# A change to a kernel

A Trainium2 kernel in Tile for eight cores. Each change is traced through the code before it is run; then its result is given, and at the end why.

## The inputs

From the reference program:

~~~python
D_MODEL = 1024
BATCH = 1
SEQ = 1024
DEPTH = 1
HEAD_DIM = 64
DIFF_HEADS = 4
DIFF_WIDTH = DIFF_HEADS * 2 * HEAD_DIM
NSA_HEADS = 8
NSA_KV_HEADS = 2
NSA_GROUP = NSA_HEADS // NSA_KV_HEADS
NSA_WIDTH = NSA_HEADS * HEAD_DIM
NSA_KV_WIDTH = NSA_KV_HEADS * HEAD_DIM
CMP_BLOCK = 32
CMP_STRIDE = 16
CMP_HIDDEN = 128
SEL_BLOCK = 64
SEL_TOPN = 16
WINDOW = 512
N_GATES = 3 * NSA_HEADS
Q_BLOCK = 128
SEL_Q_BLOCK = 32
MIX_WIDTH = DIFF_WIDTH + NSA_WIDTH
D_FF = -(-8 * D_MODEL // (3 * 256)) * 256
N_ALIBI = DIFF_HEADS + NSA_HEADS
LN_EPS = 1e-5
RMS_EPS = 1e-5
NEG_INF = -1e30
DEEPNORM_ALPHA = (2.0 * DEPTH) ** 0.25
DEEPNORM_BETA = (8.0 * DEPTH) ** -0.25
OFF_DQ = 0
OFF_DK = OFF_DQ + DIFF_WIDTH
OFF_DV = OFF_DK + DIFF_WIDTH
OFF_NQ = OFF_DV + DIFF_WIDTH
OFF_CK = OFF_NQ + NSA_WIDTH
OFF_CV = OFF_CK + NSA_KV_WIDTH
OFF_SK = OFF_CV + NSA_KV_WIDTH
OFF_SV = OFF_SK + NSA_KV_WIDTH
OFF_WK = OFF_SV + NSA_KV_WIDTH
OFF_WV = OFF_WK + NSA_KV_WIDTH
N_IN = OFF_G + N_GATES
~~~

The reference program's inputs, by name, type and shape, before any split over the cores:

~~~text
x: bfloat16 [1, 1024, 1024]
w_in: bfloat16 [1, 1024, 2840]
diff_lq1: bfloat16 [1, 64]
diff_lk1: bfloat16 [1, 64]
diff_lq2: bfloat16 [1, 64]
diff_lk2: bfloat16 [1, 64]
diff_subln_g: bfloat16 [1, 128]
cmp_pe_k: bfloat16 [1, 32, 64]
cmp_w1_k: bfloat16 [1, 2048, 128]
cmp_w2_k: bfloat16 [1, 128, 64]
cmp_pe_v: bfloat16 [1, 32, 64]
cmp_w1_v: bfloat16 [1, 2048, 128]
cmp_w2_v: bfloat16 [1, 128, 64]
w_out: bfloat16 [1, 1024, 1024]
ln1_g: bfloat16 [1, 1024]
ln1_b: bfloat16 [1, 1024]
w_gate: bfloat16 [1, 1024, 2816]
w_up: bfloat16 [1, 1024, 2816]
w_down: bfloat16 [1, 2816, 1024]
ln2_g: bfloat16 [1, 1024]
ln2_b: bfloat16 [1, 1024]
~~~

## The kernel

This version passes the check below.

~~~python
import contextlib
import numpy as np
import ml_dtypes
import concourse.bass as bass
from concourse import mybir
from concourse.kernels.custom_comms.mesh import tile_mesh_alltoall_device
F32 = mybir.dt.float32
BF = mybir.dt.bfloat16
ACT = mybir.ActivationFunctionType
ALU = mybir.AluOpType
GROUPS = [list(range(8))]
ALPHA = 2.0 ** 0.25
NEG = float(np.float32(ml_dtypes.bfloat16(-1e30)))
DFF = 2816
OFF_DQ, OFF_DK, OFF_DV, OFF_NQ = 0, 512, 1024, 1536
OFF_CK, OFF_CV, OFF_SK, OFF_SV, OFF_WK, OFF_WV, OFF_G = 2048, 2176, 2304, 2432, 2560, 2688, 2816
def input_shard_spec():
    return {}
def _split3(a):
    a = a.astype(np.float64)
    out = []
    for _ in range(3):
        t = a.astype(ml_dtypes.bfloat16)
        out.append(t)
        a = a - t.astype(np.float64)
    return np.stack(out)
def _tables():
    slopes = (2.0 ** (-8.0 * (np.arange(12) + 1) / 12)).astype(np.float32).astype(np.float64)
    aux = np.ones((8, 2, 12, 1024), ml_dtypes.bfloat16)
    pos = np.arange(1024)
    for c in range(8):
        for k, sl in enumerate((slopes[c // 2], slopes[4 + c])):
            aux[c, k, 0:3] = _split3(-8 * sl * pos)
            aux[c, k, 9:12] = _split3(8 * sl * pos)
    n = np.arange(63)
    p, f = np.arange(128)[:, None], np.arange(128)[None, :]
    tri_a = np.where(f > p, NEG, 0.0)
    tri_c = np.where(f <= p, NEG, 0.0)
    eye = np.eye(128)
    cm = np.concatenate([eye, tri_a, tri_c], 1).astype(ml_dtypes.bfloat16)
    mc = np.where((16 * n + 31)[None, :] <= pos[:, None], 0.0, NEG)
    mc = mc.reshape(8, 128, 63).transpose(1, 0, 2).reshape(128, 504)
    ah = float(ml_dtypes.bfloat16(ALPHA))
    cm2 = np.concatenate([eye * ah, eye * (ALPHA - ah), mc], 1).astype(ml_dtypes.bfloat16)
    mcT = np.where((16 * n + 31)[:, None] <= pos[None, :], 0.0, -1e30).astype(ml_dtypes.bfloat16)
    return aux, cm, cm2, mcT
def kernel(tc, ins, outs):
    nc = tc.nc
    out = outs[0]
    PE, V, S, G, SP = nc.tensor, nc.vector, nc.scalar, nc.gpsimd, nc.sync
    aux_np, cm_np, cm2_np, mcT_np = _tables()
    aux_d = nc.inline_tensor(aux_np, name="tab_aux")
    cm_d = nc.inline_tensor(cm_np, name="tab_cm")
    cm2_d = nc.inline_tensor(cm2_np, name="tab_cm2")
    mcT_d = nc.inline_tensor(mcT_np, name="tab_mct")
    x, w_in = ins["x"], ins["w_in"]
    pid = nc.sync.partition_id()
    pid_v = nc.vector.partition_id()
    with contextlib.ExitStack() as es:
        cst = es.enter_context(tc.sbuf_pool(name="cst", bufs=1))
        p1s = contextlib.ExitStack()
        wk = p1s.enter_context(tc.sbuf_pool(name="a1", bufs=1))
        ps = es.enter_context(tc.psum_pool(name="ps", bufs=1))
        def big():
            return ps.tile([128, 1024], F32, name="big", tag="big", bufs=3)
        def sm(shape, dt=F32):
            return ps.tile(shape, dt, name="sm", tag="sm", bufs=2)
        chunks = [(c, min(512, DFF - c)) for c in range(0, DFF, 512)]
        wgu = [cst.tile([128, 2, 8, 512], BF, name="wgu%d" % i, tag="wgu%d" % i) for i in range(4)]
        w_o = cst.tile([128, 8, 1024], BF, name="w_o")
        cm = cst.tile([128, 384], BF, name="cm")
        ident, triA, triC = [cm[:, 128 * k:128 * k + 128] for k in range(3)]
        cm2 = cst.tile([128, 760], BF, name="cm2")
        alh, all_ = cm2[:, 0:128], cm2[:, 128:256]
        mc = cm2[:, 256:760].rearrange("p (i n) -> p i n", n=63)
        xo = cst.tile([128, 1024], BF, name="xo")
        subg = cst.tile([128, 1], BF, name="subg")
        lnc = cst.tile([128, 2, 8], BF, name="lnc")
        lam = cst.tile([128, 4], F32, name="lam")
        subgf = cst.tile([128, 1], F32, name="subgf")
        lncf = cst.tile([128, 2, 8], F32, name="lncf")
        mhalf = cst.tile([128, 8], F32, name="mhalf")
        snd_d = cst.tile([128, 8, 128], BF, name="snd_d")
        rcv_d = cst.tile([128, 8, 128], BF, name="rcv_d")
        snd_n = cst.tile([128, 8, 64], BF, name="snd_n")
        rcv_n = cst.tile([128, 8, 64], BF, name="rcv_n")
        xT = wk.tile([128, 8, 1024], BF, name="xT")
        wA = wk.tile([128, 8, 128], BF, name="wA")
        wB = wk.tile([128, 8, 128], BF, name="wB")
        wV = wk.tile([128, 8, 164], BF, name="wV")
        xs = [wk.tile([128, 4608], BF, name="x_sb", tag="PT", bufs=2)[:, 0:4096].rearrange("p (b d) -> p b d", b=4) for _ in range(2)]
        ksnd = wk.tile([64, 1024], BF, name="ksnd")
        vsnd = wk.tile([128, 8, 32], BF, name="vsnd")
        kall = wk.tile([64, 8, 1024], BF, name="kall")
        vall = wk.tile([128, 8, 8, 32], BF, name="vall")
        qD, kD = [wk.tile([128, 1024], BF, name=n) for n in ("qD", "kD")]
        dvx = wk.tile([128, 8, 129], BF, name="dvx")
        w1 = wk.tile([128, 2, 16, 128], BF, name="w1")
        w2 = wk.tile([128, 128], BF, name="w2")
        pe = wk.tile([32, 128], BF, name="pe")
        lqs = wk.tile([128, 4, 64], BF, name="lqs")
        ck2 = wk.tile([128, 2, 1024], BF, name="ck2")
        mcT = wk.tile([63, 1024], BF, name="mcT")
        qC, qN, kS, kW = [wk.tile([128, 1024], BF, name=n) for n in ("qC", "qN", "kS", "kW")]
        svx = wk.tile([128, 8, 65], BF, name="svx")
        wvx = wk.tile([128, 8, 65], BF, name="wvx")
        gt = wk.tile([128, 8, 3], F32, name="gt")
        xr = x[0, :, :].rearrange("(b p) d -> p b d", p=128)
        def ldx(b):
            SP.dma_start(out=xs[b // 4][:, b % 4:b % 4 + 2, :], in_=xr[:, b:b + 2, :])
        def ldw(dst, off, n):
            SP.dma_start(out=dst, in_=w_in[0, :, bass.ds(off, n)].rearrange("(k p) c -> p k c", p=128))
        grp, r, hd = pid // 4, pid % 4, pid // 2
        SP.dma_start(out=cm[:], in_=cm_d[:, :])
        ldx(0)
        ldx(2)
        ldw(wA[:, :, 0:64], pid * 64 + OFF_DQ, 64)
        ldw(wA[:, :, 64:128], pid * 64 + OFF_DK, 64)
        ldx(4)
        ldx(6)
        ldw(wB[:, :, 0:64], pid * 64 + OFF_NQ, 64)
        ldw(wB[:, :, 64:128], grp * 64 + r * 128 + (r // 3) * 128 + OFF_CK, 64)
        for t in (qD, kD, qN, kS, kW):
            V.memset(t[64:128, :], 0.0)
        for t, q0 in ((kD, 64), (kS, 64), (kW, 96)):
            G.memset(t[q0:q0 + 1, :], 1.0)
        G.memset(mhalf[:], -0.5)
        epsc = cst.tile([128, 1], F32, name="epsc")
        G.memset(epsc[:], 1e-5)
        G.memset(dvx[:, :, 128:129], 1.0)
        G.memset(svx[:, :, 64:65], 1.0)
        G.memset(wvx[:, :, 64:65], 1.0)
        for t, k, q in ((qD, 0, 0), (kD, 0, 6), (qN, 1, 0), (kS, 1, 6), (kW, 1, 6)):
            SP.dma_start(out=t[65:71, :], in_=aux_d[bass.ds(pid, 1), k, q:q + 6, :].rearrange("a r c -> (a r) c"))
        ldw(wV[:, :, 0:128], hd * 128 + OFF_DV, 128)
        ldw(wV[:, :, 128:160], grp * 64 + (r % 2) * 32 + (r // 2) * 256 + OFF_SV, 32)
        ldw(wV[:, :, 160:163], pid * 3 + OFF_G, 3)
        def ldcmp(k, nm):
            SP.dma_start(out=w2[:, 64 * k:64 * k + 64], in_=ins["cmp_w2_" + nm][0, :, :])
            SP.dma_start(out=pe[16 * k:16 * k + 16, :], in_=ins["cmp_pe_" + nm][0, :, :].rearrange("(c a) d -> c (a d)", a=2))
        ldcmp(0, "k")
        ldcmp(1, "v")
        SP.dma_start(out=w1[:, 0, :, :], in_=ins["cmp_w1_k"][0, :, :].rearrange("(c p) h -> p c h", p=128))
        SP.dma_start(out=cm2[:], in_=cm2_d[:, :])
        SP.dma_start(out=mcT[:], in_=mcT_d[:, :])
        SP.dma_start(out=xo[:], in_=x[0, bass.ds(pid * 128, 128), :])
        for k, nm in enumerate(("diff_lq1", "diff_lk1", "diff_lq2", "diff_lk2")):
            SP.dma_start(out=lqs[:, k, :], in_=ins[nm][0:1, :].to_broadcast([128, 64]))
        SP.dma_start(out=lnc[:, 0, :], in_=ins["ln1_g"][0, :].rearrange("(k p) -> p k", p=128))
        SP.dma_start(out=lnc[:, 1, :], in_=ins["ln1_b"][0, :].rearrange("(k p) -> p k", p=128))
        SP.dma_start(out=subg[:], in_=ins["diff_subln_g"][0, :].rearrange("(p a) -> p a", a=1))
        wor = ins["w_out"][0, :, :].rearrange("(k p) c -> p k c", p=128)
        wr = [ins[nm][0, :, :].rearrange("(k p) c -> p k c", p=128) for nm in ("w_gate", "w_up")]
        def gu(ci):
            c, n = chunks[ci]
            return [(wgu[ci][:, a, k:k + 4, 0:n], wr[a][:, k:k + 4, c:c + n]) for k in (0, 4) for a in range(2)]
        def first(ap):
            return ap[0:1, 0, 0:1]
        pieces = [(w1[:, 1, :, :], ins["cmp_w1_v"][0, :, :].rearrange("(c p) h -> p c h", p=128))]
        pieces += [(w_o[:, k:k + 2, :], wor[:, k:k + 2, :]) for k in range(0, 8, 2)]
        for ci in range(4):
            pieces += gu(ci)
        def feed(m):
            dst, src = pieces.pop(0)
            V.tensor_copy(first(dst), m[0:1, :])
            SP.dma_start(out=dst, in_=src)
        def xpose(b0):
            pt = big()[:].bitcast(BF).rearrange("p (b k t) -> p b k t", b=2, k=8)
            for b in (b0, b0 + 1):
                for k in range(8):
                    PE.transpose(pt[:, b - b0, k, :], xs[b // 4][:, b % 4, k * 128:(k + 1) * 128], ident)
                if b in (1, 3, 6):
                    S.copy(xT[:, :, b * 128:(b + 1) * 128], pt[:, b - b0, :, :])
                else:
                    V.tensor_copy(xT[:, :, b * 128:(b + 1) * 128], pt[:, b - b0, :, :])
        def projT(w, h, dsts):
            pt = big()
            for k in range(8):
                PE.matmul(pt[:, 0:512], lhsT=w[:, k, :], rhs=xT[:, k, h * 512:(h + 1) * 512], start=(k == 0), stop=(k == 7))
            for lo, dst, eng in dsts:
                o, i = dst[0:64, h * 512:(h + 1) * 512], pt[lo:lo + 64, 0:512]
                if eng == "v":
                    V.tensor_copy(o, i)
                else:
                    S.copy(o, i)
        def projV(b0, b1):
            pt = sm([128, 3, 163])
            for b in range(b0, b1):
                for k in range(8):
                    PE.matmul(pt[:, b - b0, :], lhsT=xT[:, k, b * 128:(b + 1) * 128], rhs=wV[:, k, 0:163], start=(k == 0), stop=(k == 7))
            m = b1 - b0
            V.tensor_copy(vsnd[:, b0:b1, :], pt[:, 0:m, 128:160])
            V.tensor_copy(dvx[:, b0:b1, 0:128], pt[:, 0:m, 0:128])
            S.activation(gt[:, b0:b1, :], pt[:, 0:m, 160:163], ACT.Exp, scale=-1.0)
        class Task:
            def __init__(s, qT, kT, mrow, i, win, PT, mcol):
                s.__dict__.update(locals())
                s.lo = max(0, i - 4) if win else 0
                s.n = (i - s.lo + 1) * 128
                s.far = win and i >= 4
            def p1(s):
                i, n = s.i, s.n
                q = s.qT[:, i * 128:(i + 1) * 128]
                sp = big()
                d = n - 128
                cuts = sorted({0, d, n} | ({128} if s.far else set()) | {c for c in range(0, n, 512)})
                for c, e in zip(cuts, cuts[1:]):
                    msk = triA if c == d else (triC if s.far and c == 0 else None)
                    PE.matmul(sp[:, c:e], lhsT=q, rhs=s.kT[:, s.lo * 128 + c:s.lo * 128 + e], start=True, stop=msk is None)
                    if msk is not None:
                        PE.matmul(sp[:, c:e], lhsT=ident, rhs=msk, start=False, stop=True)
                V.tensor_reduce(out=s.mcol, in_=sp[:, 0:n], axis=mybir.AxisListType.X, op=ALU.max, negate=True)
            def pm(s):
                mp = sm([128, 128])
                a, i = s.mrow, s.i
                PE.matmul(mp[a:a + 1, :], lhsT=s.mcol, rhs=ident, start=True, stop=True)
                S.copy(s.qT[a:a + 1, i * 128:(i + 1) * 128], mp[a:a + 1, :])
            def p2(s):
                i, n = s.i, s.n
                q = s.qT[:, i * 128:(i + 1) * 128]
                sp = big()
                for j in range(s.lo, i + 1):
                    o = sp[:, (j - s.lo) * 128:(j - s.lo + 1) * 128]
                    msk = triA if j == i else (triC if s.far and j == s.lo else None)
                    PE.matmul(o, lhsT=s.kT[:, j * 128:(j + 1) * 128], rhs=q, start=True, stop=msk is None)
                    if msk is not None:
                        PE.matmul(o, lhsT=msk, rhs=ident, start=False, stop=True)
                if s.PT is None:
                    s.PT = wk.tile([128, 1024], BF, name="pt", tag="pt", bufs=4)
                S.activation(s.PT[:, 0:n], sp[:, 0:n], ACT.Exp, scale=0.125)
            def pv(s, o, vx, dv):
                for j in range(s.lo, s.i + 1):
                    a = (j - s.lo) * 128
                    PE.matmul(o, lhsT=s.PT[:, a:a + 128], rhs=vx[:, j, 0:dv + 1], start=(j == s.lo), stop=(j == s.i))
        for b in (0, 2):
            xpose(b)
        projT(wA, 0, [(0, qD, "v"), (64, kD, "s")])
        for b in (4, 6):
            xpose(b)
        projT(wA, 1, [(0, qD, "v"), (64, kD, "s")])
        PTD = wk.tile([128, 4608], BF, name="PTD", tag="PT", bufs=2)
        mall = wk.tile([128, 3, 8], BF, name="mall")
        D, off = [], 0
        for i in range(8):
            D.append(Task(qD, kD, 64, i, False, PTD[:, off:off + (i + 1) * 128], mall[:, 0, i:i + 1]))
            off += (i + 1) * 128
        L = [Task(qN, kS, 64, i, False, None, mall[:, 1, i:i + 1]) for i in range(8)]
        W = [Task(qN, kW, 96, i, True, None, mall[:, 2, i:i + 1]) for i in range(8)]
        projT(wB, 0, [(64, ksnd, "v"), (0, qN, "s")])
        projT(wB, 1, [(64, ksnd, "v"), (0, qN, "s")])
        D[0].p1()
        D[1].p1()
        D[0].pm()
        D[1].pm()
        D[2].p1()
        projV(0, 3)
        D[0].p2()
        D[3].p1()
        D[2].pm()
        projV(3, 6)
        D[1].p2()
        D[3].pm()
        feed(D[3].mcol)
        D[4].p1()
        projV(6, 8)
        D[2].p2()
        with tc.collective(replica_groups=GROUPS, shared_outs=[kall[:], vall[:]], sems=2) as cc:
            i1 = cc.remote_dma_broadcast_einops(kall[:], ksnd[:], remote_sem=cc.sems[0], repeat="R p f -> S p R f")
            i2 = cc.remote_dma_broadcast_einops(vall[:].rearrange("p r b c -> p r (b c)"), vsnd[:].rearrange("p b c -> p (b c)"), remote_sem=cc.sems[1], repeat="R p f -> S p R f")
            cc.wait_inc(cc.sems[0], i1, acquire=[kall[:]])
            cc.wait_inc(cc.sems[1], i2, acquire=[vall[:]])
        G.tensor_copy(qC[0:64, :], qN[0:64, :])
        V.tensor_scalar(gt[:], gt[:], 1.0, None, op0=ALU.add)
        V.reciprocal(gt[:], gt[:])
        D[5].p1()
        for k in (4, 5, 6, 7):
            D[k].pm()
            D[k - 1].p2()
            if k + 2 < 8:
                D[k + 2].p1()
            if k >= 5:
                feed(D[k].mcol)
        gv = (pid_v // 4) * 4
        def share(dst, k, cut=0):
            V.tensor_copy(dst, kall[:, bass.ds(gv + k, 1), cut:1024].rearrange("p a t -> p (a t)"))
        share(kS[0:64, :], 2)
        share(kW[0:64, :], 3)
        for k in range(2):
            share(ck2[0:64, k, :], k)
            share(ck2[64:128, k, 0:1023], k, 1)
        rl = wk.tile([128, 8, 4], F32, name="rl")
        acc = wk.tile([128, 8, 64], F32, name="acc")
        def pvD(i):
            o = sm([128, 129])
            D[i].pv(o[:], dvx, 128)
            rr = rl[:, i, 0:1]
            V.reciprocal(rr, o[:, 128:129])
            V.tensor_scalar(snd_d[:, i, :], o[:, 0:128], rr, None, op0=ALU.mult)
        def pvN(i):
            o = sm([128, 2, 65])
            L[i].pv(o[:, 0, :], svx, 64)
            W[i].pv(o[:, 1, :], wvx, 64)
            rr = rl[:, i, 1:3]
            V.reciprocal(rr, o[:, :, 64])
            V.tensor_tensor(out=rr, in0=rr, in1=gt[:, i, 1:3], op=ALU.mult)
            V.scalar_tensor_tensor(out=acc[:, i, :], in0=o[:, 0, 0:64], scalar=rr[:, 0:1], in1=acc[:, i, :], op0=ALU.mult, op1=ALU.add)
            V.scalar_tensor_tensor(out=snd_n[:, i, :], in0=o[:, 1, 0:64], scalar=rr[:, 1:2], in1=acc[:, i, :], op0=ALU.mult, op1=ALU.add)
        st = {}
        def cmp_a():
            peT = wk.tile([128, 32], BF, name="peT")
            ptp = sm([128, 32], BF)
            PE.transpose(ptp[:], pe[:], ident[0:32, 0:32])
            V.tensor_copy(peT[:], ptp[:])
            hp = sm([128, 2, 64])
            for kv in range(2):
                cview = ck2[:, kv, :].rearrange("p (n l) -> p l n", l=16)
                for c in range(16):
                    l = 2 * c
                    PE.matmul(hp[:, kv, 0:63], lhsT=w1[:, kv, c, :], rhs=cview[:, l % 16, l // 16:l // 16 + 63], start=(c == 0), stop=(c == 15))
                for c in range(16):
                    PE.matmul(hp[:, kv, 63:64], lhsT=w1[:, kv, c, :], rhs=peT[:, 16 * kv + c:16 * kv + c + 1], start=(c == 0), stop=(c == 15))
            hs = wk.tile([128, 2, 64], F32, name="hs")
            V.tensor_copy(hs[:], hp[:])
            hx = wk.tile([128, 2, 63], F32, name="hx")
            V.tensor_tensor(out=hx[:], in0=hs[:, :, 0:63], in1=hs[:, :, 63:64].to_broadcast([128, 2, 63]), op=ALU.add)
            h2 = wk.tile([128, 2, 63], F32, name="h2")
            V.tensor_tensor(out=h2[:], in0=hx[:], in1=hx[:], op=ALU.mult)
            V.tensor_scalar(h2[:], h2[:], 0.044715, 1.0, op0=ALU.mult, op1=ALU.add)
            V.tensor_tensor(out=h2[:], in0=h2[:], in1=hx[:], op=ALU.mult)
            S.activation(h2[:], h2[:], ACT.Tanh, scale=float(np.sqrt(2.0 / np.pi)))
            V.tensor_scalar(h2[:], h2[:], 1.0, 0.5, op0=ALU.add, op1=ALU.mult)
            hh = wk.tile([128, 2, 63], BF, name="hh")
            V.tensor_tensor(out=hh[:], in0=h2[:], in1=hx[:], op=ALU.mult)
            st["hh"] = hh
        def cmp_b():
            hh = st["hh"]
            kcT = wk.tile([65, 63], BF, name="kcT")
            G.memset(kcT[64:65, :], 1.0)
            vc = wk.tile([63, 65], BF, name="vc")
            G.memset(vc[:, 64:65], 1.0)
            kp = sm([64, 2, 64])
            PE.matmul(kp[:, 0, 0:63], lhsT=w2[:, 0:64], rhs=hh[:, 0, :], start=True, stop=True)
            PE.matmul(kp[0:63, 1, :], lhsT=hh[:, 1, :], rhs=w2[:, 64:128], start=True, stop=True)
            V.tensor_copy(kcT[0:64, :], kp[:, 0, 0:63])
            V.tensor_copy(vc[:, 0:64], kp[0:63, 1, :])
            st["kcT"], st["vc"] = kcT, vc
            mC = wk.tile([128, 8], BF, name="mC")
            sp = sm([128, 8, 64])
            for i in range(8):
                PE.matmul(sp[:, i, 0:63], lhsT=ident, rhs=mc[:, i, :], start=True, stop=False)
                PE.matmul(sp[:, i, 0:63], lhsT=qC[0:64, i * 128:(i + 1) * 128], rhs=kcT[0:64, :], start=False, stop=True)
            V.tensor_reduce(out=mC[:], in_=sp[:, :, 0:63], axis=mybir.AxisListType.X, op=ALU.max, negate=True)
            st["mC"] = mC
        def cmp_c():
            mC, kcT, vc = st["mC"], st["kcT"], st["vc"]
            mp = big()
            for i in range(8):
                PE.matmul(mp[64:65, i * 128:(i + 1) * 128], lhsT=mC[:, i:i + 1], rhs=ident, start=True, stop=True)
            S.copy(qC[64:65, :], mp[64:65, :])
            PTc = wk.tile([63, 1024], BF, name="PTc")
            sp = big()
            for c in (0, 512):
                PE.matmul(sp[0:63, c:c + 512], lhsT=ident[0:63, 0:63], rhs=mcT[:, c:c + 512], start=True, stop=False)
                PE.matmul(sp[0:63, c:c + 512], lhsT=kcT[:], rhs=qC[0:65, c:c + 512], start=False, stop=True)
            S.activation(PTc[:], sp[0:63, :], ACT.Exp, scale=0.125)
            G.memset(PTc[:, 0:31], 0.0)
            st["PTc"] = PTc
        def cmp_d(i0):
            PTc, vc = st["PTc"], st["vc"]
            o = sm([128, 4, 65])
            for a in range(4):
                PE.matmul(o[:, a, :], lhsT=PTc[:, (i0 + a) * 128:(i0 + a + 1) * 128], rhs=vc[:], start=True, stop=True)
            rr = rl[:, i0:i0 + 4, 3:4]
            V.tensor_scalar(rr, o[:, :, 64:65], 1e-30, None, op0=ALU.max)
            V.reciprocal(rr, rr)
            V.tensor_tensor(out=rr, in0=rr, in1=gt[:, i0:i0 + 4, 0:1], op=ALU.mult)
            V.tensor_tensor(out=acc[:, i0:i0 + 4, :], in0=o[:, :, 0:64], in1=rr.to_broadcast([128, 4, 64]), op=ALU.mult)
        oT = cst.tile([128, 8, 128], BF, name="oT")
        def rms():
            lscr = wk.tile([128, 64], F32, name="lscr")
            for k in range(2):
                V.scalar_tensor_tensor(out=lscr[:], in0=lqs[:, 2 * k, :], scalar=1.0, in1=lqs[:, 2 * k + 1, :], op0=ALU.mult, op1=ALU.mult, accum_out=lam[:, k:k + 1])
            S.activation(lam[:, 0:2], lam[:, 0:2], ACT.Exp)
            V.tensor_tensor(out=lam[:, 2:3], in0=lam[:, 1:2], in1=lam[:, 0:1], op=ALU.subtract)
            V.tensor_scalar(lam[:, 3:4], lam[:, 2:3], -0.2, None, op0=ALU.add)
            V.tensor_scalar(subgf[:], subg[:], 0.8, None, op0=ALU.mult)
            V.tensor_copy(lncf[:], lnc[:])
            od = wk.tile([128, 4, 128], F32, name="od")
            rd = rcv_d[:].rearrange("p (h c) e -> p h c e", c=2)
            V.scalar_tensor_tensor(out=od[:], in0=rd[:, :, 1, :], scalar=lam[:, 3:4], in1=rd[:, :, 0, :], op0=ALU.mult, op1=ALU.add)
            ss = wk.tile([128, 4], F32, name="ss")
            sq = wk.tile([128, 128], F32, name="sq")
            for h in range(4):
                V.scalar_tensor_tensor(out=sq[:], in0=od[:, h, :], scalar=1.0, in1=od[:, h, :], op0=ALU.mult, op1=ALU.mult, accum_out=ss[:, h:h + 1])
            V.tensor_scalar(ss[:], ss[:], 1.0 / 128, 1e-5, op0=ALU.mult, op1=ALU.add)
            G.tensor_tensor(out=ss[:], in0=ss[:], in1=mhalf[:, 0:4], op=ALU.pow)
            odn = wk.tile([128, 4, 128], BF, name="odn")
            for h in range(4):
                V.tensor_scalar(odn[:, h, :], od[:, h, :], ss[:, h:h + 1], None, op0=ALU.mult)
            tp = sm([128, 4, 128], BF)
            for h in range(4):
                PE.transpose(tp[:, h, :], odn[:, h, :], ident)
            V.tensor_scalar(oT[:, 0:4, :], tp[:], subgf[:], None, op0=ALU.mult)
        seq = []
        for i in range(7, -1, -1):
            seq += [W[i], L[i]]
        for s in range(20):
            if s < 16:
                seq[s].p1()
            if s == 0:
                D[7].p2()
            if s < 8:
                pvD(s)
            if s == 7:
                tile_mesh_alltoall_device(tc, rcv_d[:], snd_d[:], replica_groups=GROUPS)
            if 1 <= s < 17:
                seq[s - 1].pm()
                if s <= 13:
                    feed(seq[s - 1].mcol)
            if s == 2:
                cmp_a()
            if s == 2:
                for dst, k in ((svx, 0), (wvx, 2)):
                    V.tensor_copy(dst[:, :, 0:64].rearrange("p b (a c) -> p b a c", a=2), vall[:, bass.ds(gv + k, 2), :, :].rearrange("p a b c -> p b a c"))
            if s == 3:
                cmp_b()
            if s == 4:
                cmp_c()
            if s == 5:
                cmp_d(0)
                cmp_d(4)
            if s == 14:
                rms()
            if 2 <= s < 18:
                seq[s - 2].p2()
            if s >= 5 and s % 2 == 1 and s - 5 < 16:
                pvN(7 - (s - 5) // 2)
        mix = big()
        for h in range(2):
            sl = slice(h * 512, (h + 1) * 512)
            PE.matmul(mix[:, sl], lhsT=alh, rhs=xo[:, sl], start=True, stop=False)
            PE.matmul(mix[:, sl], lhsT=all_, rhs=xo[:, sl], start=False, stop=False)
            for k in range(4):
                PE.matmul(mix[:, sl], lhsT=oT[:, k, :], rhs=w_o[:, k, sl], start=False, stop=False)
        tile_mesh_alltoall_device(tc, rcv_n[:], snd_n[:], replica_groups=GROUPS)
        dsq = cst.tile([128, 2], F32, name="dsq")
        S.activation(dsq[:, 0:1], mhalf[:, 0:1], ACT.Sqrt, scale=-1.0)
        for dst, src in pieces:
            G.tensor_copy(first(dst), snd_n[0:1, 0, 0:1])
            SP.dma_start(out=dst, in_=src)
        p1s.close()
        wk = es.enter_context(tc.sbuf_pool(name="a2", bufs=1, reuse_waits="tile"))
        wgu += [wk.tile([128, 2, 8, n], BF, name="wgu%d" % ci) for ci, n in ((4, 512), (5, 256))]
        w_d = [wk.tile([128, 4, 1024], BF, name="w_d%d" % i) for i in range(6)]
        lnr = wk.tile([128, 4, 1024], BF, name="lnr")
        for dst, src in gu(4):
            SP.dma_start(out=dst, in_=src)
        for k, nm in enumerate(("ln1_g", "ln1_b", "ln2_g", "ln2_b")):
            SP.dma_start(out=lnr[:, k, :], in_=ins[nm][0:1, :].to_broadcast([128, 1024]))
        wdr = ins["w_down"][0, :, :].rearrange("(k p) c -> p k c", p=128)
        def ldd(i):
            for k in range(4 * i, min(22, 4 * i + 4), 2):
                SP.dma_start(out=w_d[i][:, k % 4:k % 4 + 2, :], in_=wdr[:, k:k + 2, :])
        ldd(0)
        ldd(1)
        for dst, src in gu(5):
            SP.dma_start(out=dst, in_=src)
        for i in range(2, 6):
            ldd(i)
        tp = sm([128, 4, 128], BF)
        for h in range(4):
            PE.transpose(tp[:, h, :], rcv_n[:, 2 * h:2 * h + 2, :].rearrange("p a b -> p (a b)"), ident)
        V.tensor_copy(oT[:, 4:8, :], tp[:])
        st1 = wk.tile([128, 2, 6], F32, name="st1")
        for h in range(2):
            sl = slice(h * 512, (h + 1) * 512)
            for k in range(4, 8):
                PE.matmul(mix[:, sl], lhsT=oT[:, k, :], rhs=w_o[:, k, sl], start=False, stop=(k == 7))
            V.bn_stats(st1[:, h, :], mix[:, sl])
        def ln_finish(st, name):
            mv = wk.tile([128, 5], F32, name="mv" + name)
            V.bn_aggr(mv[:, 0:2], st[:].rearrange("p a b -> p (a b)"))
            S.activation(mv[:, 2:3], mv[:, 1:2], ACT.Sqrt, bias=epsc[:])
            V.reciprocal(mv[:, 3:4], mv[:, 2:3])
            V.scalar_tensor_tensor(out=mv[:, 4:5], in0=mv[:, 0:1], scalar=-1.0, in1=mv[:, 3:4], op0=ALU.mult, op1=ALU.mult)
            return mv, mv[:, 4:5]
        mv1, nmr1 = ln_finish(st1, "1")
        xn = wk.tile([128, 1024], BF, name="xn")
        x1T = wk.tile([128, 8, 128], BF, name="x1T")
        for q in range(4):
            sl = slice(q * 256, (q + 1) * 256)
            if q % 2 == 0:
                V.tensor_scalar(xn[:, sl], mix[:, sl], mv1[:, 0:1], mv1[:, 3:4], op0=ALU.subtract, op1=ALU.mult)
            else:
                S.activation(xn[:, sl], mix[:, sl], ACT.Identity, bias=nmr1, scale=mv1[:, 3:4])
        for h in range(2):
            tp = sm([128, 4, 128], BF)
            for k in range(4 * h, 4 * h + 4):
                PE.transpose(tp[:, k % 4, :], xn[:, k * 128:(k + 1) * 128], ident)
            for k in range(4 * h, 4 * h + 4):
                if k % 2 == 0:
                    V.tensor_scalar(x1T[:, k, :], tp[:, k % 4, :], lncf[:, 0, k:k + 1], lncf[:, 1, k:k + 1], op0=ALU.mult, op1=ALU.add)
                else:
                    S.activation(x1T[:, k, :], tp[:, k % 4, :], ACT.Identity, bias=lncf[:, 1, k:k + 1], scale=lncf[:, 0, k:k + 1])
        xra = wk.tile([128, 1024], F32, name="xra")
        G.tensor_tensor(out=xra[:], in0=xn[:], in1=lnr[:, 0, :], op=ALU.mult)
        G.tensor_tensor(out=xra[:], in0=xra[:], in1=lnr[:, 1, :], op=ALU.add)
        fo = big()
        hT = wk.tile([128, 22, 128], BF, name="hT")
        def down(k0, k1, c0, c1):
            for k in range(k0, k1):
                PE.matmul(fo[:, c0:c1], lhsT=hT[:, k, :], rhs=w_d[k // 4][:, k % 4, c0:c1], start=(k == 0), stop=(k == 21))
        for ci, (c, n) in enumerate(chunks):
            gu = big()
            for a in range(2):
                for k in range(8):
                    PE.matmul(gu[:, 512 * a:512 * a + n], lhsT=x1T[:, k, :], rhs=wgu[ci][:, a, k, 0:n], start=(k == 0), stop=(k == 7))
            sg = wk.tile([128, 512], BF, name="sg", tag="sg", bufs=2)
            S.activation(sg[:, 0:n], gu[:, 0:n], ACT.Silu)
            hh = wk.tile([128, 512], BF, name="hff", tag="hff", bufs=2)
            V.tensor_tensor(out=hh[:, 0:n], in0=sg[:, 0:n], in1=gu[:, 512:512 + n], op=ALU.mult)
            nb = n // 128
            tp = sm([128, 4, 128], BF)
            for b in range(nb):
                PE.transpose(tp[:, b, :], hh[:, b * 128:(b + 1) * 128], ident)
            V.tensor_copy(hT[:, ci * 4:ci * 4 + nb, :], tp[:, 0:nb, :])
            if ci >= 2:
                down(ci * 4 - 8, ci * 4 - 4, 0, 512)
                down(ci * 4 - 8, ci * 4 - 4, 512, 1024)
        S.activation(dsq[:, 1:2], mhalf[:, 0:1], ACT.Sqrt, scale=-1.0)
        y2 = wk.tile([128, 1024], F32, name="y2")
        st2 = wk.tile([128, 2, 6], F32, name="st2")
        for h in range(2):
            sl = slice(h * 512, (h + 1) * 512)
            down(16, 22, h * 512, (h + 1) * 512)
            V.scalar_tensor_tensor(out=y2[:, sl], in0=xra[:, sl], scalar=ALPHA, in1=fo[:, sl], op0=ALU.mult, op1=ALU.add)
            V.bn_stats(st2[:, h, :], y2[:, sl])
        mv2, nmr2 = ln_finish(st2, "2")
        z = wk.tile([128, 1024], BF, name="z")
        zt = wk.tile([128, 1024], F32, name="zt")
        zall = cst.tile([128, 8, 1024], BF, name="zall", tag="wgu0")
        for sl in (slice(0, 512), slice(512, 1024)):
            d0, d1 = sl.start, sl.start + 320
            V.scalar_tensor_tensor(out=zt[:, d0:d1], in0=y2[:, d0:d1], scalar=mv2[:, 0:1], in1=lnr[:, 2, d0:d1], op0=ALU.subtract, op1=ALU.mult)
            S.activation(zt[:, d1:sl.stop], y2[:, d1:sl.stop], ACT.Identity, bias=nmr2, scale=mv2[:, 3:4])
            V.scalar_tensor_tensor(out=z[:, d0:d1], in0=zt[:, d0:d1], scalar=mv2[:, 3:4], in1=lnr[:, 3, d0:d1], op0=ALU.mult, op1=ALU.add)
            G.tensor_tensor(out=zt[:, d1:sl.stop], in0=zt[:, d1:sl.stop], in1=lnr[:, 2, d1:sl.stop], op=ALU.mult)
            G.tensor_tensor(out=z[:, d1:sl.stop], in0=zt[:, d1:sl.stop], in1=lnr[:, 3, d1:sl.stop], op=ALU.add)
        with tc.collective(replica_groups=GROUPS, shared_outs=[zall[:]], sems=2) as cc:
            incs = []
            for h in range(2):
                sl = slice(h * 512, (h + 1) * 512)
                incs.append(cc.remote_dma_broadcast_einops(zall[:, :, sl], z[:, sl], remote_sem=cc.sems[h], repeat="R p f -> S p R f"))
            for h in range(2):
                cc.wait_inc(cc.sems[h], incs[h], acquire=[zall[:, :, h * 512:(h + 1) * 512]])
        for h in range(2):
            sl = slice(h * 512, (h + 1) * 512)
            nc.sync.dma_start(out=out[0, :, sl].rearrange("(r p) f -> p r f", p=128), in_=zall[:, :, sl])
~~~

## The check

Each version is built for the chip and then run in the instruction-level simulator with its race detector on. The run must end, and the outputs must be finite and agree with the reference within bounds. A version can fail by a data race, a semaphore race, a deadlock, NaN or inf, wrong values, a read of memory that it has not written, or a refusal by the build. The simulator fills memory that was never written with NaN and refuses most reads of bytes that still belong to an earlier tile. Tile gives a tile its slot at its first write; tiles of one tag take their slots in the order in which the code first writes them, while other ready work may be reordered; a deadlock over slots is found when the kernel is built.

## Change 1, to the kernel above

~~~diff
--- before.py
+++ after.py
@@ -100,8 +100,8 @@
         pe = wk.tile([32, 128], BF, name="pe")
         lqs = wk.tile([128, 4, 64], BF, name="lqs")
         ck2 = wk.tile([128, 2, 1024], BF, name="ck2")
-        mcT = wk.tile([63, 1024], BF, name="mcT")
-        qC, qN, kS, kW = [wk.tile([128, 1024], BF, name=n) for n in ("qC", "qN", "kS", "kW")]
+        mcT = wk.tile([128, 1024], BF, name="mcT")
+        qC, qS, qW, kS, kW = [wk.tile([128, 1024], BF, name=n) for n in ("qC", "qS", "qW", "kS", "kW")]
         svx = wk.tile([128, 8, 65], BF, name="svx")
         wvx = wk.tile([128, 8, 65], BF, name="wvx")
         gt = wk.tile([128, 8, 3], F32, name="gt")
@@ -114,23 +114,36 @@
         SP.dma_start(out=cm[:], in_=cm_d[:, :])
         ldx(0)
         ldx(2)
+        ldw(wB[:, :, 0:64], pid * 64 + OFF_NQ, 64)
+        ldw(wB[:, :, 64:128], grp * 64 + r * 128 + (r // 3) * 128 + OFF_CK, 64)
+        ldx(4)
+        ldx(6)
         ldw(wA[:, :, 0:64], pid * 64 + OFF_DQ, 64)
         ldw(wA[:, :, 64:128], pid * 64 + OFF_DK, 64)
-        ldx(4)
-        ldx(6)
-        ldw(wB[:, :, 0:64], pid * 64 + OFF_NQ, 64)
-        ldw(wB[:, :, 64:128], grp * 64 + r * 128 + (r // 3) * 128 + OFF_CK, 64)
-        for t in (qD, kD, qN, kS, kW):
+        for t in (qD, kD, qS, kS, kW, qC, qW):
             V.memset(t[64:128, :], 0.0)
-        for t, q0 in ((kD, 64), (kS, 64), (kW, 96)):
-            G.memset(t[q0:q0 + 1, :], 1.0)
+        G.memset(mcT[32:64, :], 0.0)
+        G.memset(mcT[64:128, :], 0.0)
+        for t in (kD, kS, kW):
+            G.memset(t[64:65, :], 1.0)
+        mz = [wk.tile([128, 128], BF, name="mz%d" % i) for i in range(6)]
+        for t in mz:
+            G.memset(t[:], 0.0)
+        hh = wk.tile([128, 2, 128], BF, name="hh")
+        kcT = wk.tile([128, 128], BF, name="kcT")
+        vc = wk.tile([128, 65], BF, name="vc")
+        mC = wk.tile([128, 8], BF, name="mC")
+        G.memset(hh[:], 0.0)
+        G.memset(kcT[:], 0.0)
+        G.memset(kcT[64:65, 0:63], 1.0)
+        G.memset(vc[:, 64:65], 1.0)
         G.memset(mhalf[:], -0.5)
         epsc = cst.tile([128, 1], F32, name="epsc")
         G.memset(epsc[:], 1e-5)
         G.memset(dvx[:, :, 128:129], 1.0)
         G.memset(svx[:, :, 64:65], 1.0)
         G.memset(wvx[:, :, 64:65], 1.0)
-        for t, k, q in ((qD, 0, 0), (kD, 0, 6), (qN, 1, 0), (kS, 1, 6), (kW, 1, 6)):
+        for t, k, q in ((qD, 0, 0), (kD, 0, 6), (qS, 1, 0), (kS, 1, 6), (kW, 1, 6), (qW, 1, 0)):
             SP.dma_start(out=t[65:71, :], in_=aux_d[bass.ds(pid, 1), k, q:q + 6, :].rearrange("a r c -> (a r) c"))
         ldw(wV[:, :, 0:128], hd * 128 + OFF_DV, 128)
         ldw(wV[:, :, 128:160], grp * 64 + (r % 2) * 32 + (r // 2) * 256 + OFF_SV, 32)
@@ -142,7 +155,7 @@
         ldcmp(1, "v")
         SP.dma_start(out=w1[:, 0, :, :], in_=ins["cmp_w1_k"][0, :, :].rearrange("(c p) h -> p c h", p=128))
         SP.dma_start(out=cm2[:], in_=cm2_d[:, :])
-        SP.dma_start(out=mcT[:], in_=mcT_d[:, :])
+        SP.dma_start(out=mcT[0:63, :], in_=mcT_d[:, :])
         SP.dma_start(out=xo[:], in_=x[0, bass.ds(pid * 128, 128), :])
         for k, nm in enumerate(("diff_lq1", "diff_lk1", "diff_lq2", "diff_lk2")):
             SP.dma_start(out=lqs[:, k, :], in_=ins[nm][0:1, :].to_broadcast([128, 64]))
@@ -169,10 +182,8 @@
             for b in (b0, b0 + 1):
                 for k in range(8):
                     PE.transpose(pt[:, b - b0, k, :], xs[b // 4][:, b % 4, k * 128:(k + 1) * 128], ident)
-                if b in (1, 3, 6):
-                    S.copy(xT[:, :, b * 128:(b + 1) * 128], pt[:, b - b0, :, :])
-                else:
-                    V.tensor_copy(xT[:, :, b * 128:(b + 1) * 128], pt[:, b - b0, :, :])
+                V.tensor_copy(xT[:, 0:5, b * 128:(b + 1) * 128], pt[:, b - b0, 0:5, :])
+                S.copy(xT[:, 5:8, b * 128:(b + 1) * 128], pt[:, b - b0, 5:8, :])
         def projT(w, h, dsts):
             pt = big()
             for k in range(8):
@@ -193,13 +204,17 @@
             V.tensor_copy(dvx[:, b0:b1, 0:128], pt[:, 0:m, 0:128])
             S.activation(gt[:, b0:b1, :], pt[:, 0:m, 160:163], ACT.Exp, scale=-1.0)
         class Task:
-            def __init__(s, qT, kT, mrow, i, win, PT, mcol):
+            cnt = ring = 0
+            def __init__(s, qT, kT, i, win, PT):
                 s.__dict__.update(locals())
                 s.lo = max(0, i - 4) if win else 0
                 s.n = (i - s.lo + 1) * 128
                 s.far = win and i >= 4
             def p1(s):
                 i, n = s.i, s.n
+                s.mz = mz[Task.cnt % 6]
+                s.mcol = s.mz[:, 64:65]
+                Task.cnt += 1
                 q = s.qT[:, i * 128:(i + 1) * 128]
                 sp = big()
                 d = n - 128
@@ -212,9 +227,9 @@
                 V.tensor_reduce(out=s.mcol, in_=sp[:, 0:n], axis=mybir.AxisListType.X, op=ALU.max, negate=True)
             def pm(s):
                 mp = sm([128, 128])
-                a, i = s.mrow, s.i
-                PE.matmul(mp[a:a + 1, :], lhsT=s.mcol, rhs=ident, start=True, stop=True)
-                S.copy(s.qT[a:a + 1, i * 128:(i + 1) * 128], mp[a:a + 1, :])
+                i = s.i
+                PE.matmul(mp[:], lhsT=s.mz[:], rhs=ident, start=True, stop=True)
+                S.copy(s.qT[64:65, i * 128:(i + 1) * 128], mp[64:65, :])
             def p2(s):
                 i, n = s.i, s.n
                 q = s.qT[:, i * 128:(i + 1) * 128]
@@ -226,68 +241,35 @@
                     if msk is not None:
                         PE.matmul(o, lhsT=msk, rhs=ident, start=False, stop=True)
                 if s.PT is None:
-                    s.PT = wk.tile([128, 1024], BF, name="pt", tag="pt", bufs=4)
+                    s.PT = PTN[:, Task.ring % 4 * 1024:Task.ring % 4 * 1024 + 1024]
+                    Task.ring += 1
                 S.activation(s.PT[:, 0:n], sp[:, 0:n], ACT.Exp, scale=0.125)
             def pv(s, o, vx, dv):
                 for j in range(s.lo, s.i + 1):
                     a = (j - s.lo) * 128
                     PE.matmul(o, lhsT=s.PT[:, a:a + 128], rhs=vx[:, j, 0:dv + 1], start=(j == s.lo), stop=(j == s.i))
-        for b in (0, 2):
-            xpose(b)
-        projT(wA, 0, [(0, qD, "v"), (64, kD, "s")])
-        for b in (4, 6):
-            xpose(b)
-        projT(wA, 1, [(0, qD, "v"), (64, kD, "s")])
+        evB = [(64, ksnd, "v"), (0, qS, "s")]
+        evA = [(0, qD, "s"), (64, kD, "v")]
+        xpose(0)
+        xpose(2)
+        projT(wB, 0, evB)
+        xpose(4)
+        xpose(6)
+        projT(wB, 1, evB)
+        projT(wA, 0, evA)
+        projT(wA, 1, evA)
         PTD = wk.tile([128, 4608], BF, name="PTD", tag="PT", bufs=2)
-        mall = wk.tile([128, 3, 8], BF, name="mall")
+        PTN = wk.tile([128, 4608], BF, name="PTN", tag="PT", bufs=2)
         D, off = [], 0
         for i in range(8):
-            D.append(Task(qD, kD, 64, i, False, PTD[:, off:off + (i + 1) * 128], mall[:, 0, i:i + 1]))
+            D.append(Task(qD, kD, i, False, PTD[:, off:off + (i + 1) * 128]))
             off += (i + 1) * 128
-        L = [Task(qN, kS, 64, i, False, None, mall[:, 1, i:i + 1]) for i in range(8)]
-        W = [Task(qN, kW, 96, i, True, None, mall[:, 2, i:i + 1]) for i in range(8)]
-        projT(wB, 0, [(64, ksnd, "v"), (0, qN, "s")])
-        projT(wB, 1, [(64, ksnd, "v"), (0, qN, "s")])
-        D[0].p1()
-        D[1].p1()
-        D[0].pm()
-        D[1].pm()
-        D[2].p1()
-        projV(0, 3)
-        D[0].p2()
-        D[3].p1()
-        D[2].pm()
-        projV(3, 6)
-        D[1].p2()
-        D[3].pm()
-        feed(D[3].mcol)
-        D[4].p1()
-        projV(6, 8)
-        D[2].p2()
-        with tc.collective(replica_groups=GROUPS, shared_outs=[kall[:], vall[:]], sems=2) as cc:
-            i1 = cc.remote_dma_broadcast_einops(kall[:], ksnd[:], remote_sem=cc.sems[0], repeat="R p f -> S p R f")
-            i2 = cc.remote_dma_broadcast_einops(vall[:].rearrange("p r b c -> p r (b c)"), vsnd[:].rearrange("p b c -> p (b c)"), remote_sem=cc.sems[1], repeat="R p f -> S p R f")
-            cc.wait_inc(cc.sems[0], i1, acquire=[kall[:]])
-            cc.wait_inc(cc.sems[1], i2, acquire=[vall[:]])
-        G.tensor_copy(qC[0:64, :], qN[0:64, :])
-        V.tensor_scalar(gt[:], gt[:], 1.0, None, op0=ALU.add)
-        V.reciprocal(gt[:], gt[:])
-        D[5].p1()
-        for k in (4, 5, 6, 7):
-            D[k].pm()
-            D[k - 1].p2()
-            if k + 2 < 8:
-                D[k + 2].p1()
-            if k >= 5:
-                feed(D[k].mcol)
-        gv = (pid_v // 4) * 4
+        seq = list(D)
+        for i in range(7, -1, -1):
+            seq += [Task(qS, kS, i, False, None), Task(qW, kW, i, True, None)]
+        st = {}
         def share(dst, k, cut=0):
             V.tensor_copy(dst, kall[:, bass.ds(gv + k, 1), cut:1024].rearrange("p a t -> p (a t)"))
-        share(kS[0:64, :], 2)
-        share(kW[0:64, :], 3)
-        for k in range(2):
-            share(ck2[0:64, k, :], k)
-            share(ck2[64:128, k, 0:1023], k, 1)
         rl = wk.tile([128, 8, 4], F32, name="rl")
         acc = wk.tile([128, 8, 64], F32, name="acc")
         def pvD(i):
@@ -298,19 +280,21 @@
             V.tensor_scalar(snd_d[:, i, :], o[:, 0:128], rr, None, op0=ALU.mult)
         def pvN(i):
             o = sm([128, 2, 65])
-            L[i].pv(o[:, 0, :], svx, 64)
-            W[i].pv(o[:, 1, :], wvx, 64)
+            seq[22 - 2 * i].pv(o[:, 0, :], svx, 64)
+            seq[23 - 2 * i].pv(o[:, 1, :], wvx, 64)
             rr = rl[:, i, 1:3]
             V.reciprocal(rr, o[:, :, 64])
             V.tensor_tensor(out=rr, in0=rr, in1=gt[:, i, 1:3], op=ALU.mult)
             V.scalar_tensor_tensor(out=acc[:, i, :], in0=o[:, 0, 0:64], scalar=rr[:, 0:1], in1=acc[:, i, :], op0=ALU.mult, op1=ALU.add)
             V.scalar_tensor_tensor(out=snd_n[:, i, :], in0=o[:, 1, 0:64], scalar=rr[:, 1:2], in1=acc[:, i, :], op0=ALU.mult, op1=ALU.add)
-        st = {}
-        def cmp_a():
+        def cmp_1():
             peT = wk.tile([128, 32], BF, name="peT")
             ptp = sm([128, 32], BF)
             PE.transpose(ptp[:], pe[:], ident[0:32, 0:32])
             V.tensor_copy(peT[:], ptp[:])
+            st["peT"] = peT
+        def cmp_2():
+            peT = st["peT"]
             hp = sm([128, 2, 64])
             for kv in range(2):
                 cview = ck2[:, kv, :].rearrange("p (n l) -> p l n", l=16)
@@ -327,54 +311,50 @@
             V.tensor_tensor(out=h2[:], in0=hx[:], in1=hx[:], op=ALU.mult)
             V.tensor_scalar(h2[:], h2[:], 0.044715, 1.0, op0=ALU.mult, op1=ALU.add)
             V.tensor_tensor(out=h2[:], in0=h2[:], in1=hx[:], op=ALU.mult)
-            S.activation(h2[:], h2[:], ACT.Tanh, scale=float(np.sqrt(2.0 / np.pi)))
+            st["hx"], st["h2"] = hx, h2
+        def cmp_3():
+            S.activation(st["h2"][:], st["h2"][:], ACT.Tanh, scale=float(np.sqrt(2.0 / np.pi)))
+        def cmp_4():
+            hx, h2 = st["hx"], st["h2"]
             V.tensor_scalar(h2[:], h2[:], 1.0, 0.5, op0=ALU.add, op1=ALU.mult)
-            hh = wk.tile([128, 2, 63], BF, name="hh")
-            V.tensor_tensor(out=hh[:], in0=h2[:], in1=hx[:], op=ALU.mult)
-            st["hh"] = hh
-        def cmp_b():
-            hh = st["hh"]
-            kcT = wk.tile([65, 63], BF, name="kcT")
-            G.memset(kcT[64:65, :], 1.0)
-            vc = wk.tile([63, 65], BF, name="vc")
-            G.memset(vc[:, 64:65], 1.0)
-            kp = sm([64, 2, 64])
-            PE.matmul(kp[:, 0, 0:63], lhsT=w2[:, 0:64], rhs=hh[:, 0, :], start=True, stop=True)
-            PE.matmul(kp[0:63, 1, :], lhsT=hh[:, 1, :], rhs=w2[:, 64:128], start=True, stop=True)
-            V.tensor_copy(kcT[0:64, :], kp[:, 0, 0:63])
-            V.tensor_copy(vc[:, 0:64], kp[0:63, 1, :])
-            st["kcT"], st["vc"] = kcT, vc
-            mC = wk.tile([128, 8], BF, name="mC")
+            V.tensor_tensor(out=hh[:, :, 0:63], in0=h2[:], in1=hx[:], op=ALU.mult)
+        def cmp_5():
+            kp = sm([128, 2, 64])
+            PE.matmul(kp[:, 0, 0:63], lhsT=w2[:], rhs=hh[:, 0, 0:63], start=True, stop=True)
+            PE.matmul(kp[:, 1, :], lhsT=hh[:, 1, :], rhs=w2[:, 64:128], start=True, stop=True)
+            V.tensor_copy(kcT[0:64, 0:63], kp[0:64, 0, 0:63])
+            V.tensor_copy(vc[:, 0:64], kp[:, 1, :])
+        def cmp_6():
             sp = sm([128, 8, 64])
             for i in range(8):
                 PE.matmul(sp[:, i, 0:63], lhsT=ident, rhs=mc[:, i, :], start=True, stop=False)
-                PE.matmul(sp[:, i, 0:63], lhsT=qC[0:64, i * 128:(i + 1) * 128], rhs=kcT[0:64, :], start=False, stop=True)
+                PE.matmul(sp[:, i, 0:63], lhsT=qC[:, i * 128:(i + 1) * 128], rhs=kcT[:, 0:63], start=False, stop=True)
             V.tensor_reduce(out=mC[:], in_=sp[:, :, 0:63], axis=mybir.AxisListType.X, op=ALU.max, negate=True)
-            st["mC"] = mC
-        def cmp_c():
-            mC, kcT, vc = st["mC"], st["kcT"], st["vc"]
+        def cmp_7():
             mp = big()
             for i in range(8):
                 PE.matmul(mp[64:65, i * 128:(i + 1) * 128], lhsT=mC[:, i:i + 1], rhs=ident, start=True, stop=True)
             S.copy(qC[64:65, :], mp[64:65, :])
-            PTc = wk.tile([63, 1024], BF, name="PTc")
+        def cmp_8():
+            PTc = wk.tile([128, 1024], BF, name="PTc")
             sp = big()
             for c in (0, 512):
-                PE.matmul(sp[0:63, c:c + 512], lhsT=ident[0:63, 0:63], rhs=mcT[:, c:c + 512], start=True, stop=False)
-                PE.matmul(sp[0:63, c:c + 512], lhsT=kcT[:], rhs=qC[0:65, c:c + 512], start=False, stop=True)
-            S.activation(PTc[:], sp[0:63, :], ACT.Exp, scale=0.125)
-            G.memset(PTc[:, 0:31], 0.0)
+                PE.matmul(sp[:, c:c + 512], lhsT=ident, rhs=mcT[:, c:c + 512], start=True, stop=False)
+                PE.matmul(sp[:, c:c + 512], lhsT=kcT[:], rhs=qC[:, c:c + 512], start=False, stop=True)
+            S.activation(PTc[:], sp[:], ACT.Exp, scale=0.125)
+            V.memset(PTc[:, 0:31], 0.0)
             st["PTc"] = PTc
-        def cmp_d(i0):
-            PTc, vc = st["PTc"], st["vc"]
-            o = sm([128, 4, 65])
-            for a in range(4):
-                PE.matmul(o[:, a, :], lhsT=PTc[:, (i0 + a) * 128:(i0 + a + 1) * 128], rhs=vc[:], start=True, stop=True)
-            rr = rl[:, i0:i0 + 4, 3:4]
-            V.tensor_scalar(rr, o[:, :, 64:65], 1e-30, None, op0=ALU.max)
-            V.reciprocal(rr, rr)
-            V.tensor_tensor(out=rr, in0=rr, in1=gt[:, i0:i0 + 4, 0:1], op=ALU.mult)
-            V.tensor_tensor(out=acc[:, i0:i0 + 4, :], in0=o[:, :, 0:64], in1=rr.to_broadcast([128, 4, 64]), op=ALU.mult)
+        def cmp_9():
+            for i0 in (0, 4):
+                PTc = st["PTc"]
+                o = sm([128, 4, 65])
+                for a in range(4):
+                    PE.matmul(o[:, a, :], lhsT=PTc[:, (i0 + a) * 128:(i0 + a + 1) * 128], rhs=vc[:], start=True, stop=True)
+                rr = rl[:, i0:i0 + 4, 3:4]
+                V.tensor_scalar(rr, o[:, :, 64:65], 1e-30, None, op0=ALU.max)
+                V.reciprocal(rr, rr)
+                V.tensor_tensor(out=rr, in0=rr, in1=gt[:, i0:i0 + 4, 0:1], op=ALU.mult)
+                V.tensor_tensor(out=acc[:, i0:i0 + 4, :], in0=o[:, :, 0:64], in1=rr.to_broadcast([128, 4, 64]), op=ALU.mult)
         oT = cst.tile([128, 8, 128], BF, name="oT")
         def rms():
             lscr = wk.tile([128, 64], F32, name="lscr")
@@ -401,40 +381,46 @@
             for h in range(4):
                 PE.transpose(tp[:, h, :], odn[:, h, :], ident)
             V.tensor_scalar(oT[:, 0:4, :], tp[:], subgf[:], None, op0=ALU.mult)
-        seq = []
-        for i in range(7, -1, -1):
-            seq += [W[i], L[i]]
-        for s in range(20):
-            if s < 16:
-                seq[s].p1()
-            if s == 0:
-                D[7].p2()
-            if s < 8:
-                pvD(s)
-            if s == 7:
-                tile_mesh_alltoall_device(tc, rcv_d[:], snd_d[:], replica_groups=GROUPS)
-            if 1 <= s < 17:
-                seq[s - 1].pm()
-                if s <= 13:
-                    feed(seq[s - 1].mcol)
-            if s == 2:
-                cmp_a()
-            if s == 2:
-                for dst, k in ((svx, 0), (wvx, 2)):
-                    V.tensor_copy(dst[:, :, 0:64].rearrange("p b (a c) -> p b a c", a=2), vall[:, bass.ds(gv + k, 2), :, :].rearrange("p a b c -> p b a c"))
-            if s == 3:
-                cmp_b()
-            if s == 4:
-                cmp_c()
-            if s == 5:
-                cmp_d(0)
-                cmp_d(4)
-            if s == 14:
-                rms()
-            if 2 <= s < 18:
-                seq[s - 2].p2()
-            if s >= 5 and s % 2 == 1 and s - 5 < 16:
-                pvN(7 - (s - 5) // 2)
+        def exchange():
+            with tc.collective(replica_groups=GROUPS, shared_outs=[kall[:], vall[:]], sems=2) as cc:
+                i1 = cc.remote_dma_broadcast_einops(kall[:], ksnd[:], remote_sem=cc.sems[0], repeat="R p f -> S p R f")
+                i2 = cc.remote_dma_broadcast_einops(vall[:].rearrange("p r b c -> p r (b c)"), vsnd[:].rearrange("p b c -> p (b c)"), remote_sem=cc.sems[1], repeat="R p f -> S p R f")
+                cc.wait_inc(cc.sems[0], i1, acquire=[kall[:]])
+                cc.wait_inc(cc.sems[1], i2, acquire=[vall[:]])
+            G.tensor_copy(qC[0:64, :], qS[0:64, :])
+            G.tensor_copy(qW[0:64, :], qS[0:64, :])
+        def ext_k():
+            share(kS[0:64, :], 2)
+            share(kW[0:64, :], 3)
+            for k in range(2):
+                share(ck2[0:64, k, :], k)
+                share(ck2[64:128, k, 0:1023], k, 1)
+        def ext_v():
+            for dst, k in ((svx, 0), (wvx, 2)):
+                V.tensor_copy(dst[:, :, 0:64].rearrange("p b (a c) -> p b a c", a=2), vall[:, bass.ds(gv + k, 2), :, :].rearrange("p a b c -> p b a c"))
+        def a2a_d():
+            tile_mesh_alltoall_device(tc, rcv_d[:], snd_d[:], replica_groups=GROUPS)
+        def gates():
+            V.tensor_scalar(gt[:], gt[:], 1.0, None, op0=ALU.add)
+            V.reciprocal(gt[:], gt[:])
+        gv = (pid_v // 4) * 4
+        extra = {1: [lambda: projV(0, 3)], 2: [lambda: projV(3, 6)], 3: [lambda: projV(6, 8), exchange], 4: [gates, cmp_1],
+                 6: [ext_k], 8: [cmp_2], 9: [ext_v, cmp_3], 10: [cmp_4, cmp_5], 11: [cmp_6], 12: [cmp_7], 13: [cmp_8], 14: [cmp_9, a2a_d], 21: [rms]}
+        for k in range(29):
+            if k < 24:
+                seq[k].p1()
+            if 1 <= k < 25:
+                seq[k - 1].pm()
+                if 4 <= k < 22 and len(pieces) > 4:
+                    feed(seq[k - 1].mcol)
+            if 2 <= k < 26:
+                seq[k - 2].p2()
+            for f in extra.get(k, ()):
+                f()
+            if 5 <= k < 13:
+                pvD(k - 5)
+            if k >= 13 and k % 2 == 1 and k - 13 < 16:
+                pvN(7 - (k - 13) // 2)
         mix = big()
         for h in range(2):
             sl = slice(h * 512, (h + 1) * 512)
~~~

### Trace

1. Diff, hunk by hunk:
- Tiles: `mcT` becomes 128 partitions; `qN` becomes `qS`, and `qW` is added.
- Loads: `wB` is loaded before `wA`. There are new memsets on `qC`, `qW` and `mcT[32:128]`, and the ones row of `kW` moves from 96 to 64. The tiles `mz0..5` are new; `hh`, `kcT`, `vc`, `mC` move up from the compression functions, the first three enlarged.
- `xpose`: each block's PSUM evacuation is split 5/3 between Vector and Scalar.
- `Task`: the max column is `mz[cnt % 6][:, 64:65]`; `pm` uses the full `mz`; the probability tiles are a ring of four 1024-column slices of `PTN` (tag `PT`).
- Order: B is projected before A; `seq` is D0..D7, then L7, W7, ... L0, W0.
- `pvN` indexes `seq[22-2i]` and `seq[23-2i]`.
- Compression is split into `cmp_1..cmp_9`, with full 128-row operands.
- A 29-trip loop with an `extra` table replaces the old order; `feed` stops at four pieces.

2. Space. The four `pt` buffers (8 KiB per partition) and `mall` go. Added are one 2 KiB `qW`, 1.5 KiB of `mz`, and a few hundred bytes for `hh` and `kcT`. Usage shrinks. PSUM stays at 3 × 2 banks for `big` plus 2 for `sm`.

3. Slots of tag `PT`. `xs[0]` and `xs[1]` hold both. `PTD` is first written by D0's `p2` at k=2, `PTN` by `seq[8].p2()` at k=10. All `xs` reads are the transposes before the loop, so both releases can happen and the first-write order matches the code order. No cycle appears.

4. Does the four-deep ring overwrite live probabilities? `seq[8..11].p2` runs at k=10..13 into slices 0..3. `pvN(7)` at k=13 reads slices 0 and 1, and `seq[12].p2` rewrites slice 0 at k=14, later in the code. A middle trip: `pvN(4)` at k=19 reads `seq[14]`, `seq[15]` (slices 2, 3); `seq[18].p2` takes slice 2 at k=20. Last: `pvN(0)` at k=27 reads `seq[22]`, `seq[23]`, written at k=24 and 25. Tile's history of accesses to `PTN` keeps that order. The ring holds.

5. `mz` and `pm`. `p1` of task k writes column 64 of `mz[k % 6]`; `pm` at k+1 multiplies it by `ident`, giving row 64 = the column and zeros elsewhere. Reuse is six trips later. `S.copy(s.qT[64:65, ...], mp[64:65, :])` then sets the row that meets `kD`, `kS` or `kW` row 64 = 1.0. At `p1` that row is still 0.0 from the memset. Rows 65..70 of `qW` come from `aux_d`, and rows 0..63 from the copy in `exchange` at k=3, ahead of W7's `p1` at k=9. All written.

6. Exchange and feed. `projV` finishes at k=3 before `exchange`; `ext_k` at k=6 precedes L7's `p1` at k=8 and `cmp_2` at k=8; `ext_v` at k=9 precedes `pvN(7)`. There are 1+4+16 = 21 pieces; feeds from k=4 take 17 and leave the last four (`gu(3)`) for the tail. The first, `w1[:, 1]`, goes at k=4, before `cmp_2`. Column 1023 of the lower half of `ck2` stays unwritten, but the view reaches at most 16·63+14 = 1022.

7. `xpose` split. Vector and Scalar read the same 2 KiB bank for each b. The Trainium skill's PSUM page makes two engines reading one bank × quadrant together a collision, but Tile's bank tracking serializes same-bank accesses of two engines within a tensor. The destinations `xT[:, 0:5]` and `xT[:, 5:8]` together cover all eight k.

8. Padded compression rows. `mcT` rows 63..127 are 0.0: the memsets write 32..127 and the DMA then covers 0..62. `kcT` columns 63..127 are zero in every row, because only `kcT[64:65, 0:63]` and `kcT[0:64, 0:63]` are set later. So `sp` rows 63..127 are 0, and `Exp` with scale 0.125 puts 1.0 in `PTc` there (past column 30). What do those rows meet? `vc[:, 0:64]` is zero in them, since `hh[:, 1, 63:128]` is zero, but `G.memset(vc[:, 64:65], 1.0)` sets all 128 rows. The denominator `o[:, :, 64:65]` therefore gains 65 spurious units, while the real sum is at most about 63. The compressed branch is scaled down by more than half: finite, wrong. Whether that alone exceeds the unseen bound is not settled by the printed lines.

9. Who writes `acc` before `pvN` reads it? `pvN` has `in1=acc[:, i, :]` in the instruction whose output is also `acc[:, i, :]`. The only initial writer is `cmp_9`, `V.tensor_tensor(out=acc[:, i0:i0 + 4, :], ...)`. `extra` places it at `14: [cmp_9, a2a_d]`. The loop has `if k >= 13 and k % 2 == 1 and k - 13 < 16: pvN(7 - (k - 13) // 2)`, so k=13 calls `pvN(7)`. At k=13 the extras run only `cmp_8`.

10. Could reordering rescue that read? Tile orders accesses by the code: the read of `acc[:, 7, :]` at k=13 precedes the write at k=14, so `cmp_9` becomes the later, write-after-read party. Both are Vector instructions on the same bytes and cannot be swapped. In the old code `cmp_d(0)` and `cmp_d(4)` at s=5 stood ahead of `pvN(7)` in the same trip; that order is lost by one trip. `acc` is one `wk` tile with no memset, so partitions 0..127 of block 7 are unwritten when `pvN(7)` reads them. `pvN(6)` at k=15 and later follow `cmp_9` and are covered. `snd_n[:, 7, :]` is then computed from the unwritten block.

11. Remaining places. `a2a_d` at k=14 follows `pvD(7)` at k=12; `rms` at k=21 follows it; `gates` at k=4 follows all three `projV` calls. These are in order.

12. Weighing. The early read of `acc[:, 7, :]` is certain on every schedule and is met at k=13, before any output. The inflated denominator is a second, later-visible fault giving finite errors. The forecast is a read of never-written memory at `pvN(7)`, which would otherwise show as NaN.

Verdict before the run: it reads memory that it has not written, or goes out of bounds (chance of passing: 3 in 100).

### Result

The version read memory that it had not written, or went out of bounds.

~~~text
concourse.bass_interp.WorkerFailure: Worker process crashed during simulation: 1 (exit code 1), 2 (exit code 1), 3 (exit code 1), 4 (exit code 1), 5 (exit code 1), 6 (exit code 1), 7 (exit code 1), 8 (exit code 1)
Worker 1 raised RuntimeError: Attempt to read data for sbuf tensor acc_354 (id: 65) accessed memory that's uninitialized
(The other workers' errors are in this exception's `raised`, and on stderr.)
~~~

## Trying a fix

Step 9 found it: the message's uninitialized `acc_354` is `acc`, read by `pvN(7)` at k=13 while `cmp_9` stands at 14. Putting `cmp_9` behind `cmp_8` supplies the write, with its input ready. Step 8's denominator is mended too: ones only in `vc[0:63, 64:65]`, zeros below.

~~~diff
--- before.py
+++ after.py
@@ -137,5 +137,6 @@
         G.memset(kcT[:], 0.0)
         G.memset(kcT[64:65, 0:63], 1.0)
-        G.memset(vc[:, 64:65], 1.0)
+        G.memset(vc[:, 64:65], 0.0)
+        G.memset(vc[0:63, 64:65], 1.0)
         G.memset(mhalf[:], -0.5)
         epsc = cst.tile([128, 1], F32, name="epsc")
@@ -406,5 +407,5 @@
         gv = (pid_v // 4) * 4
         extra = {1: [lambda: projV(0, 3)], 2: [lambda: projV(3, 6)], 3: [lambda: projV(6, 8), exchange], 4: [gates, cmp_1],
-                 6: [ext_k], 8: [cmp_2], 9: [ext_v, cmp_3], 10: [cmp_4, cmp_5], 11: [cmp_6], 12: [cmp_7], 13: [cmp_8], 14: [cmp_9, a2a_d], 21: [rms]}
+                 6: [ext_k], 8: [cmp_2], 9: [ext_v, cmp_3], 10: [cmp_4, cmp_5], 11: [cmp_6], 12: [cmp_7], 13: [cmp_8, cmp_9], 14: [a2a_d], 21: [rms]}
         for k in range(29):
             if k < 24:
~~~

Extras run before `pvN` in a trip, so `cmp_9` writes all eight blocks of `acc` before `pvN(7)` reads one. The 65 padding rows of `PTc` now meet zeros in every column of `vc`, so numerator and denominator count only the 63 real blocks. No tile is added, and the `sm` tiles keep two slots with short uses. What remains is a fault after k=13 that the early stop hid, such as a race or wrong values; none shows in the recount. Chance of passing: 85 in 100.

The patched version passed the check.

The run confirms that both edits together end in finite outputs within the bounds; the version was not run on a chip. The order edit cures the unwritten read. It gives up only the trip between `cmp_8` and `cmp_9`, and `a2a_d` stays at 14. The order edit was not run without the `vc` edit, so the run does not show whether the 65 spurious units would have broken the bound.

## Why change 1 failed

Tile takes the order of a read and a write from the code, so the first writer of a buffer must stand in the code ahead of its first reader. An update in place, as `pvN` makes of `acc[:, i, :]`, is also a read.

The second fault is one of arithmetic: a padded row must add zero to every column of the result that is used, the one that sums the denominator included. Zeros in either operand do that, if the other is finite there. Before the change `vc` and `PTc` had 63 partitions, so no padded row existed.

A chip would be harmed too: block 7 of `snd_n` would be built on stale SBUF bytes, without the compressed branch (by the code; not run).

The trace in hindsight. Steps 9 and 10 decided it, and both hold. The recount agrees with steps 4 and 6: 21 pieces, 17 feeds, ring slices 0..3, view limit 1022.

Step 8's second fault is absent from the patched version: rows 63..127 of column 64 of `vc` are 0.0 there.

To carry over. When stages are moved into a per-trip table, check for each buffer that a consumer reads, an update in place included, that the bytes are written in an earlier trip, or earlier within the same trip, than the consumer's first call. When operands are padded to full height, check that the padded rows add zero to every column that is used, the denominator's included.
